# A change to a kernel

A Trainium2 kernel in raw Bass. Each change is traced through the code before it is run; then its result is given, and at the end why.

## The inputs

From the reference program:

~~~python
D_MODEL = 1024
BATCH = 1
SEQ = 2048
DEPTH = 1
CONV_WIDTH = D_MODEL // 2
CONV_KERNEL = 31
SSM_WIDTH = D_MODEL // 2
SSM_GROUP = 16
SSM_GROUPS = SSM_WIDTH // SSM_GROUP
SSM_STATE = 64
FFN_HIDDEN = ((8 * D_MODEL + 3 * 256 - 1) // (3 * 256)) * 256
IN_COLS = 2 * CONV_WIDTH + SSM_WIDTH + 2 * D_MODEL
N_MOD = 6
EPS = 1e-6
DT_MIN = 1e-3
DT_MAX = 1e-1
kernel_name = "hybrid_conv_s5_gated_block"
_drawn_inputs = setup_inputs
def setup_inputs(seed: int = 0) -> dict:
    key = jax.random.key(seed)
    ks = jax.random.split(key, 32)
    f32 = jnp.float32
    L, D, G, P, H = DEPTH, D_MODEL, SSM_GROUPS, SSM_STATE, SSM_GROUP
    def nrm(k, shape, fan_in):
        return jax.random.normal(k, shape, f32) * fan_in ** -0.5
    def gain(k, shape):
        return 1.0 + 0.05 * jax.random.normal(k, shape, f32)
    n_idx = jnp.arange(P, dtype=f32)
    a_re = -0.5 + 0.01 * jax.random.normal(ks[8], (L, G, P), f32)
    a_im = math.pi * n_idx[None, None, :] + 0.01 * jax.random.normal(ks[9], (L, G, P), f32)
    log_dt = jax.random.uniform(ks[10], (L, G), f32, math.log(DT_MIN), math.log(DT_MAX))
    return {
        "x": jax.random.normal(ks[0], (BATCH, SEQ, D), f32),
        "c": jax.random.normal(ks[1], (BATCH, D), f32),
        "w_ada": nrm(ks[2], (L, D, N_MOD * D), D) * 0.5,
        "b_ada": 0.02 * jax.random.normal(ks[3], (L, N_MOD * D), f32),
        "norm1_g": gain(ks[4], (L, D)),
        "w_in": nrm(ks[5], (L, D, IN_COLS), D),
        "conv_w": nrm(ks[6], (L, CONV_KERNEL, CONV_WIDTH), CONV_KERNEL),
        "conv_b": 0.02 * jax.random.normal(ks[7], (L, CONV_WIDTH), f32),
        "conv_ln_g": gain(ks[11], (L, CONV_WIDTH)),
        "conv_ln_b": 0.02 * jax.random.normal(ks[12], (L, CONV_WIDTH), f32),
        "conv_proj": nrm(ks[13], (L, CONV_WIDTH, D), CONV_WIDTH),
        "ssm_a_re": a_re,
        "ssm_a_im": a_im,
        "ssm_b_re": nrm(ks[14], (L, G, P, H), 2 * H),
        "ssm_b_im": nrm(ks[15], (L, G, P, H), 2 * H),
        "ssm_c_re": nrm(ks[16], (L, G, H, P), P),
        "ssm_c_im": nrm(ks[17], (L, G, H, P), P),
        "ssm_d": jax.random.normal(ks[18], (L, SSM_WIDTH), f32),
        "ssm_log_dt": log_dt,
        "ssm_glu": nrm(ks[19], (L, SSM_WIDTH, 2 * D), SSM_WIDTH),
        "w_out": nrm(ks[20], (L, D, D), D),
        "norm2_g": gain(ks[21], (L, D)),
        "w_ffn_in": nrm(ks[22], (L, D, 2 * FFN_HIDDEN), D),
        "w_ffn_out": nrm(ks[23], (L, FFN_HIDDEN, D), FFN_HIDDEN),
        "final_g": gain(ks[24], (D,)),
    }
def setup_inputs(seed=0):
    import zlib
    import numpy as np
    out = dict(_drawn_inputs(seed))
    spreads = {}
    factors = {'b_ada': 3.234,
     'norm1_g': 8.0,
     'conv_b': 8.0,
     'conv_ln_g': 8.0,
     'conv_ln_b': 25.82,
     'ssm_a_re': 64.0,
     'ssm_a_im': 64.0,
     'ssm_b_re': 64.0,
     'ssm_b_im': 64.0,
     'ssm_c_re': 64.0,
     'ssm_c_im': 64.0,
     'ssm_log_dt': 64.0,
     'norm2_g': 3.82}
    for name, (base, spread) in spreads.items():
        noise = np.random.default_rng([zlib.crc32(name.encode()), seed]).standard_normal(out[name].shape)
        drawn = base * np.exp(spread * noise) if base else spread * noise
        out[name] = __import__('jax').numpy.asarray(drawn.astype(out[name].dtype))
    for name, factor in factors.items():
        out[name] = (out[name] * factor).astype(out[name].dtype)
    return out
~~~

## The kernel

This version passes the check below. Parts that the changes do not touch are left out, as marked.

~~~python
from contextlib import ExitStack
import numpy as np
import concourse.bass as bass
from concourse import mybir
ALU = mybir.AluOpType
ACT = mybir.ActivationFunctionType
F32 = mybir.dt.float32
F32R = mybir.dt.float32r
BF16 = mybir.dt.bfloat16
I32 = mybir.dt.int32
P = 128
EPS = 1e-6
class Steps:
    def __init__(self, sem, phases):
        self.sem, self.at, self.base, self.per, self.names = sem, {}, {}, {}, {}
# ... lines 16 to 28 left out
    def step(self, phase, name):
        want = self.names[phase][self.next[phase]]
        assert want == name, f"{phase}: {name} where {want} stands"
        self.next[phase] += 1
        return self.sem, 1
    def after(self, phase, b, name, it=0):
        at, width = self.at[phase, name]
        return self.sem, self.base[phase] + at + b * self.per[phase] + it * width
    def before(self, phase, b, name, it=0):
        at, width = self.at[phase, name]
# ... lines 39 to 41 left out
        return self.sem, v + b * self.per[phase] + (0 if it is None else it * width)
    def start(self, phase, b):
        return self.sem, self.base[phase] + b * self.per[phase]
# ... lines 45 to 47 left out
def build(nc, x, c, w_ada, b_ada, norm1_g, w_in, conv_w, conv_b, conv_ln_g, conv_ln_b, conv_proj,
          ssm_a_re, ssm_a_im, ssm_b_re, ssm_b_im, ssm_c_re, ssm_c_im, ssm_d, ssm_log_dt, ssm_glu,
          w_out, norm2_g, w_ffn_in, w_ffn_out, final_g, out):
    SEQ, D = x.shape[1], x.shape[2]
    TAPS, CW = conv_w.shape[1], conv_w.shape[2]
    G, NST, HG = ssm_b_re.shape[1:]
# ... lines 54 to 58 left out
    KD = D // P
# ... lines 60 to 62 left out
    T = P // HG
    NC = TB // T
    GQ = 512 // NC
    NQ = G // GQ
    GT = P // HG
    HALO = TAPS - 1
# ... lines 69 to 74 stand in the diff
    o_ssm, o_gl = 2 * CW, 2 * CW + SW
    MIX_CHUNKS = [("in", o_ssm + m * P) for m in range(KS)]
# ... lines 77 to 79 left out
    for p in range(KD // 2):
        MIX_CHUNKS += [("glu", 2 * p * P), ("glu", D + 2 * p * P)]
# ... lines 82 to 91 left out
    vk_d = nc.dram_tensor("vk_scratch", (P, G, 2, P), F32).ap()
    x_d, out_d = x[0], out[0]
# ... lines 94 to 99 left out
    ada_d = w_ada[0].rearrange("(k p) n -> p k n", p=P)
    with ExitStack() as ctx:
        cursor = [(nc.sbuf_base + 63) // 64 * 64]
        def place(name, shape, dtype=F32, at=None):
            size = int(np.prod(shape[1:])) * (2 if dtype == BF16 else 4)
            off = cursor[0] if at is None else at
            t = nc.alloc_sbuf_tensor_at(name, list(shape), dtype, offset=off)
            if at is None:
                cursor[0] = (off + size + 63) // 64 * 64
            return t
        raw_at = cursor[0]
# ... lines 111 to 121 left out
        g2b = place("g2b", [P, D])
        ident = place("ident", [P, P])
# ... lines 124 to 129 left out
        nsign = place("nsign", [P, 1])
        mod = place("mod", [P, 4 * KD])
        vt = place("vt", [P, 6 * KD + 3 * KD + 3 * KC])
        bmod, c_in, ng = vt[:, 0:6 * KD], vt[:, 6 * KD:7 * KD], vt[:, 7 * KD:9 * KD]
        cvec = vt[:, 9 * KD:].rearrange("p (a k) -> p a k", a=3)
        scale = [place(f"scale{n}", [P, KD]) for n in range(2)]
# ... lines 136 to 139 left out
        g1b = place("g1b", [P, D])
# ... lines 141 to 169 left out
        cursor[0] = end_kept
        u8 = place("u8", [P, G, NC])
        wst = place("wst", [P, G, NC + 1])
        cursor[0] = over
# ... lines 174 to 178 left out
        cursor[0] = kept
        vm = place("vm", [P, G, T + 1, HG])
        wm = place("wm", [P, G, T, HG])
        kst = place("kst", [HG, G, T, HG])
        bx1 = place("bx1", [P, G, HG])
        bx2 = place("bx2", [P, G, HG])
        b1 = place("b1", [P, G, HG])
        b2 = place("b2", [P, G, HG])
# ... lines 187 to 193 stand in the diff
        sv = place("sv", [P, 12, G])
        iota_i = place("iota_i", [P, NC + 1], I32)
        iota_f = place("iota_f", [P, NC + 1])
        cact = place("cact", [P, KD])
# ... lines 198 to 209 stand in the diff
        ktmp = place("ktmp", [P, NC + 1, G])
        jarg = place("jarg", [P, 2, T + 1, G])
        jtmp = place("jtmp", [P, T + 1, G])
        assert cursor[0] <= tr_at
        bank = [ctx.enter_context(nc.psum_tensor(f"bank{i}", [P, 512], F32)) for i in range(8)]
        Z, Q = [0, 1, 2, 3], [4, 5, 6, 7]
        def sem(name):
            return ctx.enter_context(nc.semaphore(name))
        R = range
        norm_act = ["ns0", "ns1", "ns2", "ns3", "nsd"]
        norm_dve = ["nms", "nr", "nx0", "nx1", "nx2", "nx3"]
        h_steps = [f"h{k}" for k in R(KD)]
# ... lines 222 to 241 left out
        for f in R(2):
# ... lines 243 to 252 stand in the diff
        act_mix = [f"us{m}" for m in R(KS)] + [f"ug{m}" for m in R(KC)] + [f"S{q}" for q in R(NQ)]
# ... lines 254 to 257 left out
        act_mix += ["zb0", "zb1"] + [f"sq{m}" for m in R(KC)] + ["zb2", "zb3", "lsd"] + norm_act
# ... lines 259 to 265 stand in the diff
            ("ffn", NB, [(act_loop, FI), (act_out, 1)])])
        CUT = [0, 7, 8, 26, TAPS]
        taps = lambda n: [f"c{t}_{m}" for t in R(CUT[n], CUT[n + 1]) for m in R(KC)]
# ... lines 269 to 290 left out
        vec = Steps(sem("vector_done"), [
# ... lines 292 to 324 left out
        def bank_free(phase, b, n, it=0):
            use = [m for m in order[phase] if plan.get((phase, m)) == plan[phase, n]]
            j = use.index(n)
            if j and not (n in pe_loop):
                who, step = reader(phase, use[j - 1]) if use[j - 1][:2] != "fg" else (scal, "fs" + use[j - 1][2])
                last = FI - 1 if use[j - 1] in pe_loop else 0
                return who.after(phase, b, step, last)
            if n in pe_loop:
                who, step = (scal, "fs" + n[2]) if n[:2] == "fg" else (vec, "fm" + n[2])
                return who.before(phase, b, step, it)
            who, step = reader(phase, use[-1])
            return who.before(phase, b, step, None)
        raw_in = [sem(f"raw_in{s}") for s in R(RAW)]
        hi_done = sem("hi_done")
        split_done = sem("split_done")
        ssm_in = [sem(f"ssm_in{s}") for s in R(3)]
        xs_in = sem("xs_in")
        uz_out, u8_in, y_out, yz_in = sem("uz_out"), sem("u8_in"), sem("y_out"), sem("yz_in")
        xr_in = [sem(f"xr_in{s}") for s in R(4)]
        x2_out = [sem(f"x2_out{s}") for s in R(4)]
# ... lines 345 to 356 stand in the diff
        for s in pe_mix:
# ... lines 358 to 361 left out
        assert n == NMIX
# ... lines 363 to 372 left out
        def _(dve):
            v = nc.vector
            def link(ins, name=None):
                mark["n"] = mark.get("n", 0) + 1
                ins.then_inc(pro_v, 1)
                dve.wait_ge(pro_v, mark["n"])
                if name:
                    mark[name] = mark["n"]
            dve.wait_ge(consts, 9)
# ... lines 382 to 402 left out
            def split(hi, lo, src, steps, phase, b, it=0):
                v.tensor_copy(hi, src).then_inc(*vec.step(phase, steps[0]))
                wait_self(phase, b, steps[0], it)
                v.tensor_tensor(lo, src, hi.bitcast(F32), ALU.subtract).then_inc(*vec.step(phase, steps[1]))
            def norm_scale(phase, b):
                dve.wait_ge(*scal.after(phase, b, "ns3"))
                v.tensor_scalar(ss[:], ss[:], 1.0 / D, EPS, ALU.mult, ALU.add).then_inc(*vec.step(phase, "nms"))
                dve.wait_ge(*scal.after(phase, b, "nsd"))
                v.reciprocal(rs[:], sd[:]).then_inc(*vec.step(phase, "nr"))
                wait_self(phase, b, "nr")
                for i in R(TT):
                    v.tensor_scalar(xs[:, i, :], xs[:, i, :], rs[:, i:i + 1], None, ALU.mult)\
                        .then_inc(*vec.step(phase, f"nx{i}"))
# ... lines 416 to 445 stand in the diff
            link(v.tensor_tensor(lg, dt, ar, ALU.mult))
            link(v.tensor_tensor(jexp[:], iota_f[:, 0:T + 1].unsqueeze(2).broadcast_to([P, T + 1, G]),
                                 lg.unsqueeze(1).broadcast_to([P, T + 1, G]), ALU.mult))
# ... lines 449 to 468 stand in the diff
            e_r, e_i = jer[:, 1, :], jei[:, 1, :]
            link(v.tensor_scalar(nr, e_r, -1.0, None, ALU.add))
            link(v.tensor_tensor(t0, ar, ar, ALU.mult))
            link(v.tensor_tensor(t1, ai, ai, ALU.mult))
            link(v.tensor_tensor(den, t0, t1, ALU.add))
# ... lines 474 to 476 left out
            link(v.tensor_tensor(qr, t0, t1, ALU.add))
# ... lines 478 to 480 left out
            link(v.tensor_tensor(qi, t0, t1, ALU.subtract))
# ... lines 482 to 487 stand in the diff
                                        op0=ALU.mult, op1=ALU.add))
            link(v.tensor_tensor(b2[:], bx2[:], by_h(qr), ALU.mult))
# ... lines 490 to 507 stand in the diff
            link(v.tensor_tensor(kst[:, :, 0, :], kst[:, :, 0, :], ddiag[:], ALU.add), "kst")
            with dve.Fori(0, NB) as b:
# ... lines 510 to 513 left out
                def conv(part):
                    for t in R(CUT[part], CUT[part + 1]):
                        for m in R(KC):
                            src = uc[:, m, t:t + TB]
                            w = cwt[:, m, t:t + 1]
                            if t == 0:
                                wait_self("mix", b, f"u{m}")
                                ins = v.tensor_scalar(yc[:, m, :], src, w, cvec[:, 0, m:m + 1], ALU.mult, ALU.add)
                            else:
                                wait_self("mix", b, f"c{t - 1}_{m}")
                                ins = v.scalar_tensor_tensor(out=yc[:, m, :], in0=src, scalar=w, in1=yc[:, m, :],
                                                             op0=ALU.mult, op1=ALU.add)
                            ins.then_inc(*vec.step("mix", f"c{t}_{m}"))
# ... lines 527 to 631 left out
            with dve.Fori(0, NB) as b:
# ... lines 633 to 651 left out
                for f in R(2):
                    for i in R(TT):
# ... lines 654 to 659 left out
                        part = x3[:, i, f * HALF:(f + 1) * HALF]
                        v.tensor_tensor(part, part, dt_[i][:], ALU.add).then_inc(*vec.step("ffn", f"pb{f}{i}"))
                dve.wait_ge(*scal.after("ffn", b, f"fq{TT - 1}"))
                v.tensor_scalar(ss[:], ss[:], 1.0 / D, EPS, ALU.mult, ALU.add).then_inc(*vec.step("ffn", "fms"))
# ... lines 664 to 671 left out
        def _(act):
# ... lines 673 to 684 left out
            def load_small():
                for n, (re, im) in enumerate(((ssm_c_re, ssm_c_im), (ssm_c_im, ssm_c_re))):
                    flat = lambda a: a[0].rearrange("g h p -> (g h) p").rearrange("(t q) p -> q t p", q=P)
                    yield act.dma_start(cx[:, n, :, 0:NST], flat(re))
                    yield act.dma_start(cx[:, n, :, NST:], flat(im))
                for half in R(2):
                    rows = slice(half * NST, (half + 1) * NST)
                    for dst, src in ((bx1, (ssm_b_re, ssm_b_im)[half]), (bx2, (ssm_b_im, ssm_b_re)[half])):
# ... lines 693 to 700 stand in the diff
                mark["vectors"] += 16
            def load_xs(src, row):
                for i in R(TT):
                    act.dma_start(xs[:, i, :], src[bass.ds(row + i * P, P), :]).then_inc(xs_in, 16)
            def norm_stats(phase, b, n_loads):
                act.wait_ge(xs_in, n_loads)
                for i in R(TT):
                    if i:
                        act.wait_ge(*scal.after(phase, b, f"ns{i - 1}"))
                    s.activation(junk[:], xs[:, i, :], ACT.Square, accum_out=ss[:, i:i + 1])\
                        .then_inc(*scal.step(phase, f"ns{i}"))
                act.wait_ge(*vec.after(phase, b, "nms"))
                s.activation(sd[:], ss[:], ACT.Sqrt).then_inc(*scal.step(phase, "nsd"))
            def h_tile(phase, b, k, slot, which, free):
                act.wait_ge(*tensor.after(phase, b, f"h{k}"))
                if free:
# ... lines 717 to 732 stand in the diff
            s.activation(jei[:], jarg[:, 0, :, :], ACT.Sin).then_inc(*scal.step("pro", "sj"))
            s.activation(jer[:], jarg[:, 1, :, :], ACT.Sin, bias=half_pi[:, 0:1]).then_inc(*scal.step("pro", "cj"))
# ... lines 735 to 740 stand in the diff
                h_tile("pro", 0, k, k % 4, 0, vec.after("pro", 0, f"hl{k - 4}") if k >= 4 else None)
            for n in R(8):
                act.wait_ge(*tensor.after("pro", 0, f"wt{n}"))
                s.activation(wm[:, 4 * n:4 * n + 4, :, :].rearrange("p g s h -> p (g s h)"), bank[n % 4][:], ACT.Copy)\
                    .then_inc(*scal.step("pro", f"wt{n}"))
            for n in R(8):
                act.wait_ge(*tensor.after("pro", 0, f"kk{n}"))
                s.activation(kst[:, 4 * n:4 * n + 4, :, :].rearrange("p g s h -> p (g s h)"), bank[n % 4][0:HG, :],
                             ACT.Copy).then_inc(*scal.step("pro", f"kk{n}"))
            act.wait_ge(*scal.after("pro", 0, "wt7"))
            act.dma_start(wt_d, wm[:].rearrange("p g s h -> p g (s h)")).then_inc(mat_out, 16)
            act.wait_ge(pro_v, mark["vm"])
            act.dma_start(vk_d[:, :, 0, :], vm[:, :, 1:, :].rearrange("p g s h -> p g (s h)")).then_inc(mat_out, 16)
            act.wait_ge(pro_v, mark["kst"])
            for t in R(T):
                rows = vk_d[t * HG:(t + 1) * HG, :, 1, :]
                act.dma_start(rows[:, :, t * HG:], kst[:, :, 0:T - t, :].rearrange("p g s h -> p g (s h)"))\
                    .then_inc(mat_out, 16)
                if t:
# ... lines 760 to 765 stand in the diff
                                 bank[plan["mix", f"us{m}"]][:].rearrange("p (c s) -> p c s", s=T), ACT.Copy)\
# ... lines 767 to 770 left out
                for t in R(T):
# ... lines 772 to 781 left out
                def gate(i):
                    act.wait_ge(*tensor.after("mix", b, f"gl{i}"))
                    dst = (sg_c if i < KD else sg_s)[:, i % KD, :]
                    s.activation(dst, bank[plan["mix", f"gl{i}"]][:], ACT.Sigmoid).then_inc(*scal.step("mix", f"gl{i}"))
# ... lines 786 to 885 left out
        def _(pe):
            t = nc.tensor
            pe.wait_ge(consts, 9)
            pe.wait_ge(vectors_in, mark["vectors"])
# ... lines 890 to 915 stand in the diff
                    pe.wait_ge(*bank_free(phase, b, f"h{k}"))
                if k == 0:
                    pe.wait_ge(*vec.after(phase, b, f"nx{TT - 1}"))
                for i in R(TT):
# ... lines 920 to 934 stand in the diff
                for j in R(4):
# ... lines 936 to 942 stand in the diff
                for j in R(4):
                    g = 4 * n + j
# ... lines 945 to 951 stand in the diff
                t.matmul(dst, wh, xl, start=False, stop=False)
                return t.matmul(dst, wl, xh, start=False, stop=last)
            with pe.Fori(0, NB) as b:
# ... lines 955 to 959 left out
                def layer(name, ws, first_col, width, kt, xh, xl):
                    pe.wait_ge(*bank_free("mix", b, name))
                    hi = w_hi[ws][:].rearrange("p (k n) -> p k n", n=width)
                    lo = w_lo[ws][:].rearrange("p (k n) -> p k n", n=width)
                    for k in R(kt):
                        ins = three(bank[plan["mix", name]][:], hi[:, k, first_col:first_col + P],
                                    lo[:, k, first_col:first_col + P], xh[:, k, :], xl[:, k, :], k == 0, k == kt - 1)
                    ins.then_inc(*tensor.step("mix", name))
# ... lines 968 to 977 left out
                    layer(f"us{m}", next_chunk(), 0, P, KD, h_hi, h_lo)
# ... lines 979 to 984 stand in the diff
                    pe.wait_ge(*bank_free("mix", b, f"S{q}"))
                    for j in R(GQ):
                        ins = t.matmul(bank[plan["mix", f"S{q}"]][:, j * NC:(j + 1) * NC], mat[:, j, :],
                                       u8[:, q * GQ + j, :], start=True, stop=True)
                    ins.then_inc(*tensor.step("mix", f"S{q}"))
# ... lines 990 to 1005 left out
                for q in R(NQ):
                    pe.wait_ge(*vec.after("mix", b, f"Ds{q}"))
                    pe.wait_ge(*bank_free("mix", b, f"Y{q}"))
                    for half in R(2):
                        mat = next_ssm()[:].rearrange("p (g a n) -> p g a n", g=GQ // 2, a=2)
                        for j in R(GQ // 2):
                            g = q * GQ + half * (GQ // 2) + j
                            dst = bank[plan["mix", f"Y{q}"]][:, (g % GQ) * NC:(g % GQ + 1) * NC]
                            t.matmul(dst, mat[:, j, 0, :], wst[:, g, 0:NC], start=True, stop=False)
                            ins = t.matmul(dst, mat[:, j, 1, :], u8[:, g, :], start=False, stop=True)
# ... lines 1016 to 1022 left out
                def mean(name, src):
                    pe.wait_ge(*bank_free("mix", b, name))
                    for m in R(KC):
                        ins = t.matmul(bank[plan["mix", name]][:], mean_w[:], src[:, m, :], start=(m == 0),
# ... lines 1027 to 1077 left out
            with pe.Fori(0, NB) as b:
                with pe.Fori(0, FI) as it:
                    for n, name in enumerate(pe_loop):
# ... lines 1081 to 1083 left out
                        for k in R(KD):
                            cols = slice(k * P, (k + 1) * P)
                            ins = three(bank[plan["ffn", name]][:], w_hi[ws][:, cols], w_lo[ws][:, cols],
# ... lines 1087 to 1097 left out
                for f in R(2):
                    for j in R(KF // 2):
                        slot = next_chunk()
                        for kk in R(2):
                            k = 2 * j + kk
                            for i in R(TT):
                                if k == 0:
                                    pe.wait_ge(*bank_free("ffn", b, f"p{f}{i}"))
                                dst = bank[plan["ffn", f"p{f}{i}"]][:]
                                cols = slice(i * P, (i + 1) * P)
# ... lines 1108 to 1110 left out
                                ins = t.matmul(dst, hid_hi[:, k, cols], w_lo[slot][:, wcols], start=False,
                                               stop=(k == KF - 1))
                                if k == KF - 1:
                                    ins.then_inc(*tensor.step("ffn", f"p{f}{i}"))
                        if j < KF // 2 - 1:
                            ins.then_inc(*tensor.step("ffn", f"fc{f}_{j}"))
# ... lines 1117 to 1120 left out
        def _(pool):
            g = nc.gpsimd
            g.memset(ident[:], 0.0).then_inc(consts, 1)
            g.memset(turn[:], 0.0).then_inc(consts, 1)
            pool.wait_ge(consts, 2)
            g.affine_select(out=ident[:], in_=ident[:], compare_op=ALU.not_equal, fill=1.0, base=0,
                            pattern=[[-1, P]], channel_multiplier=1).then_inc(consts, 1)
            g.affine_select(out=turn[:], in_=turn[:], compare_op=ALU.not_equal, fill=1.0, base=-NST,
                            pattern=[[-1, P]], channel_multiplier=1).then_inc(consts, 1)
            pool.wait_ge(consts, 4)
            g.affine_select(out=turn[:], in_=turn[:], compare_op=ALU.not_equal, fill=-1.0, base=NST,
                            pattern=[[-1, P]], channel_multiplier=1).then_inc(consts, 1)
            g.iota(iota_i[:], pattern=[[1, NC + 1]], base=0, channel_multiplier=0).then_inc(consts, 1)
            g.memset(sign[:], 1.0).then_inc(split_done, 1)
            g.memset(nsign[:], -1.0).then_inc(split_done, 1)
            g.memset(zero1[:], 0.0).then_inc(split_done, 1)
            g.memset(eps1[:], EPS).then_inc(x2_out[0], 1)
            g.memset(half_pi[:], float(np.pi / 2)).then_inc(x2_out[1], 1)
# ... lines 1139 to 1149 stand in the diff
                    first = b * NMIX
                    pool.wait_ge(raw_in[n % RAW], 16 * (b * (NMIX // RAW) + n // RAW + 1))
# ... lines 1152 to 1156 left out
                    src, hi, lo = raw[n % RAW], w_hi[n % SPL], w_lo[n % SPL]
                    g.tensor_tensor(hi[:], src[:], zeros, ALU.add).then_inc(hi_done, 1)
                    pool.wait_ge(hi_done, first + n + 1)
                    g.tensor_tensor(lo[:], src[:], hi[:].bitcast(F32), ALU.subtract).then_inc(split_done, 1)
            with pool.Fori(0, NB) as b:
                for n in R(NFFN):
# ... lines 1163 to 1172 left out
                    src, hi, lo = raw[n % RAW], w_hi[n % SPL], w_lo[n % SPL]
                    g.tensor_tensor(hi[:], src[:], zeros, ALU.add).then_inc(hi_done, 1)
                    pool.wait_ge(hi_done, first + n + 1)
# ... lines 1176 to 1188 stand in the diff
                if key[0] == "in":
                    d, src = dst[:].rearrange("p (k n) -> p k n", n=P), win_d[:, :, key[1]:key[1] + P]
                elif key[0] in ("proj", "glu"):
                    d = dst[:].rearrange("p (k n) -> p k n", n=2 * P)
                    src = (proj_d if key[0] == "proj" else glu_d)[:, :, key[1]:key[1] + 2 * P]
                elif key[0] == "out":
                    d = dst[:].rearrange("p (k n) -> p k n", n=HALF)
                    src = wout_d[:, 2 * key[2]:2 * key[2] + 2, key[1] * HALF:(key[1] + 1) * HALF]
                elif key[0] == "fin":
                    d, src = dst[:].rearrange("p (k n) -> p k n", n=P), fin_d[:, :, key[1]:key[1] + P]
                else:
                    d = dst[:].rearrange("p (k n) -> p k n", n=HALF)
                    src = fout_d[:, 2 * key[2]:2 * key[2] + 2, key[1] * HALF:(key[1] + 1) * HALF]
# ... lines 1202 to 1208 stand in the diff
                    else:
                        sp.wait_ge(*tensor.start("mix", b))
# ... lines 1211 to 1214 left out
                        src = vk_d[:, m * GQ // 2:(m + 1) * GQ // 2, :, :].rearrange("p g a n -> p (g a n)")
# ... lines 1216 to 1221 stand in the diff
            with sp.Fori(0, NB) as b:
# ... lines 1223 to 1248 left out
~~~

## The check

Each version is built for the chip and then run in the instruction-level simulator with its race detector on. The run must end, and the outputs must be finite and agree with the reference within bounds. A version can fail by a data race, a semaphore race, a deadlock, NaN or inf, wrong values, a read of memory that it has not written, or a refusal by the build. The simulator fills memory that was never written with NaN and refuses most reads of bytes that still belong to an earlier tile.

## Change 1, to the kernel above

~~~diff
--- before.py
+++ after.py
@@ -69,6 +69,11 @@
     CH = 1024
     HALF = D // 2
     ADA = 3
+    SLABS = [("pe", k, h, r) for k in range(5) for h in range(2) for r in range(2)]
+    for n, at in enumerate((2, 7, 12, 17)):
+        SLABS.insert(at, ("pool", 5, n // 2, n % 2))
+    last_slab = lambda kind: SLABS.index(("pe", kind, 1, 1))
+    first_gate = last_slab(1) + 1
     RAW, SPL = 3, 2
     assert 2 * NST == P and KC == 4 and KS == 4 and KD == 8 and NQ == 4 and x.shape[0] == 1
     assert KF % 2 == 0 and GT == T
@@ -187,7 +192,9 @@
         c1 = place("c1", [P, G, HG])
         c2 = place("c2", [P, G, HG])
         cx = place("cx", [P, 2, 4, P])
+        ptmp_at = cursor[0]
         ptmp = place("ptmp", [P, G, HG])
+        modrow = place("modrow", [4, HALF], at=ptmp_at)
         jexp = place("jexp", [P, T + 1, G])
         jer = place("jer", [P, T + 1, G])
         jei = place("jei", [P, T + 1, G])
@@ -198,12 +205,15 @@
         dvec = place("dvec", [HG, G])
         zrow = place("zrow", [HG, P])
         cbc = place("cbc", [P, KD, P])
+        ones = place("ones", [P, P])
+        zc = place("zc", [P, KD, 7])
         ddiag = place("ddiag", [HG, G, HG])
         nat_v = place("nat_v", [6 * KD + 3 * KD + 3 * KC, P])
         nat_a = place("nat_a", [2 * G, P])
         nat_w = place("nat_w", [KC * TAPS, P])
         assert cursor[0] <= end_kept, (cursor[0], end_kept)
-        ada = [place(f"ada{s}", [P, KD, 256], at=raw_at + s * KD * 256 * 4) for s in range(ADA)]
+        ada = [place(f"ada{s}", [P, KD // 2, HALF], at=raw_at + s * KD * HALF * 2) for s in range(ADA)]
+        acc = place("acc", [P, 2, HALF], at=raw_at + ADA * KD * HALF * 2)
         bg = place("bg", [P, 2, D], at=dt_at)
         cursor[0] = h_at
         karg = place("karg", [P, 2, NC + 1, G])
@@ -243,10 +253,10 @@
             for j in R(KF // 2 - 1):
                 pe_out += [f"fc{f}_{j}"] + ([f"h{j - 1}"] if f == 0 and 1 <= j <= KD else [])
             pe_out += [f"p{f}{i}" for i in R(TT)]
-        ada_steps = lambda lo, hi: [f"ada{n}" for n in R(lo, hi)]
-        ADA_KINDS = [0, 1, 2, 3, 4, 5]
-        pe_pro = ["v0", "v1", "v2", "ct0", "ct1"] + ada_steps(0, 8) + h_steps + ada_steps(8, 16)
-        pe_pro += [f"wt{n}" for n in R(8)] + ada_steps(16, 24) + [f"kk{n}" for n in R(8)]
+        ada_steps = lambda lo, hi: [f"ada{n}" for n in R(lo, hi) if SLABS[n][0] == "pe"]
+        pe_pro = ["v0", "v1", "v2"] + ada_steps(0, first_gate) + ["mt", "ct0", "ct1"] + h_steps
+        pe_pro += [f"wt{n}" for n in R(8)] + ada_steps(first_gate, len(SLABS)) + ["mt2", "sg0", "sg1"]
+        pe_pro += [f"kk{n}" for n in R(8)]
         tensor = Steps(sem("tensor_done"), [
             ("pro", 1, [(pe_pro, 1)]), ("mix", NB, [(pe_mix, 1)]), ("mid", 1, [(h_steps, 1)]),
             ("ffn", NB, [(pe_loop, FI), (pe_out, 1)])])
@@ -259,7 +269,7 @@
         act_mix += ["si0", "si1", "zb4", "zb5", "si2", "si3", "zb6", "zb7"] + h_steps
         act_loop = ["fs0", "fs1"]
         act_out = norm_act + h_steps + [f"fq{i}" for i in R(TT)] + ["fsd"]
-        act_pro = ["cs", "dt"] + norm_act + ["ej", "m8", "sj", "cj", "sk", "ck"] + h_steps
+        act_pro = ["cs", "dt", "ej", "m8", "sj", "cj", "sk", "ck"] + norm_act + h_steps
         act_pro += [f"wt{n}" for n in R(8)] + [f"kk{n}" for n in R(8)]
         scal = Steps(sem("scalar_done"), [
             ("pro", 1, [(act_pro, 1)]), ("mix", NB, [(act_mix, 1)]), ("mid", 1, [(norm_act + h_steps, 1)]),
@@ -345,12 +355,15 @@
         x3_in, final_out = sem("x3_in"), sem("final_out")
         vectors_in = sem("vectors_in")
         small_in = sem("small_in")
+        bg_in = sem("bg_in")
         consts = sem("consts")
         ada_in = [sem(f"ada_in{s}") for s in R(ADA)]
-        ada_done = sem("ada_done")
+        acc_done = sem("acc_done")
+        acc_link = sem("acc_link")
         pro_v = sem("prologue_vector")
         mat_out = sem("mat_out")
         fg_in = sem("fg_in")
+        SMALL_LOADS = 4 + 4 + 1
         mark = {}
         chunk_no = {}
         n = 0
@@ -416,30 +429,28 @@
             def h_split(phase, b, k):
                 dve.wait_ge(*scal.after(phase, b, f"h{k}"))
                 split(h_hi[:, k, :], h_lo[:, k, :], tr[k % 4][:], hh(k), phase, b)
-            def modulation(n):
-                kind, part = divmod(n, 4)
-                kind = ADA_KINDS[kind]
-                dve.wait_ge(*tensor.after("pro", 0, f"ada{n}"))
-                if kind in (2, 5):
-                    cols = slice(part * 256, (part + 1) * 256)
-                    v.tensor_tensor((g1b if kind == 2 else g2b)[:, cols], bank[4 + n % 4][:, 0:256],
-                                    bg[:, kind // 3, cols], ALU.add).then_inc(ada_done, 1)
-                    return
-                col = (kind if kind < 2 else kind - 1) * KD + part * 2
-                v.tensor_tensor(mod[:, col:col + 2], bank[4 + n % 4][:, 0:2],
-                                bmod[:, kind * KD + part * 2:kind * KD + part * 2 + 2], ALU.add).then_inc(ada_done, 1)
-                if part == 3 and kind in (1, 4):
-                    which = kind // 4
-                    dve.wait_ge(ada_done, n + 1)
-                    link(v.tensor_scalar(scale[which][:], mod[:, (2 * which + 1) * KD:(2 * which + 2) * KD],
-                                         1.0, None, ALU.add))
-                    link(v.tensor_tensor(scale[which][:], scale[which][:], ng[:, which * KD:(which + 1) * KD],
-                                         ALU.mult), f"scale{which}")
+            def scale_of(which):
+                link(v.tensor_scalar(scale[which][:], mod[:, (2 * which + 1) * KD:(2 * which + 2) * KD],
+                                     1.0, None, ALU.add))
+                link(v.tensor_tensor(scale[which][:], scale[which][:], ng[:, which * KD:(which + 1) * KD],
+                                     ALU.mult), f"scale{which}")
+            def shift_and_scale(which):
+                dve.wait_ge(*tensor.after("pro", 0, f"ada{last_slab((1, 4)[which])}"))
+                link(v.tensor_copy(modrow[:], bank[5][0:4, :]), f"modrow{which}")
+                dve.wait_ge(*tensor.after("pro", 0, ("mt", "mt2")[which]))
+                by_row = lambda a: a.rearrange("p (r j) -> p r j", j=4)
+                link(v.tensor_tensor(by_row(mod[:, 2 * which * KD:2 * (which + 1) * KD]),
+                                     bank[6][:, 0:16].rearrange("p (j r) -> p r j", j=4),
+                                     by_row(bmod[:, 3 * which * KD:(3 * which + 2) * KD]), ALU.add))
+                scale_of(which)
             dve.wait_ge(*tensor.after("pro", 0, "v2"))
             nv = 6 * KD + 3 * KD + 3 * KC
             link(v.tensor_copy(sv[:, 0:2, :].rearrange("p a g -> p (a g)"), bank[0][:, 0:2 * G]))
             link(v.tensor_copy(vt[:], bank[1][:, 0:nv]), "vt")
             link(v.tensor_copy(cwt[:].rearrange("p m t -> p (m t)"), bank[2][:, 0:KC * TAPS]))
+            dve.wait_ge(*scal.after("pro", 0, "cs"))
+            link(v.tensor_copy(zc[:, :, 3], cact[:]), "zc")
+            link(v.tensor_copy(cbc[:], cact[:].unsqueeze(2).broadcast_to([P, KD, P])), "cbc")
             ar, ai, dt, th, lg, ph, t0, t1 = (sv[:, n, :] for n in R(8))
             qr, qi, nr, den = (sv[:, n, :] for n in R(8, 12))
             dve.wait_ge(*scal.after("pro", 0, "dt"))
@@ -449,20 +460,10 @@
             link(v.tensor_tensor(th, dt, ai, ALU.mult))
             reduce_angle(th, th, t0)
             angles(jarg, jtmp, th, T + 1, "jargs")
-            dve.wait_ge(*tensor.after("pro", 0, "ct1"))
             flat2 = lambda a: a[:].rearrange("p a b -> p (a b)")
-            link(v.tensor_scalar(flat2(c1), bank[3][:], nsign[:, 0:1], None, ALU.mult))
-            link(v.tensor_scalar(flat2(c2), bank[4][:], -1.0, None, ALU.mult), "cc")
-            norm_scale("pro", 0)
             link(v.tensor_scalar(ph, th, float(T), None, ALU.mult))
             reduce_angle(ph, ph, t0)
             angles(karg, ktmp, ph, NC + 1, "kargs")
-            dve.wait_ge(*scal.after("pro", 0, "cs"))
-            link(v.tensor_copy(cbc[:], cact[:].unsqueeze(2).broadcast_to([P, KD, P])), "cbc")
-            for n in R(8):
-                modulation(n)
-            for k in R(KD):
-                h_split("pro", 0, k)
             dve.wait_ge(*scal.after("pro", 0, "cj"))
             link(v.tensor_tensor(jer[:], jexp[:], jer[:], ALU.mult))
             link(v.tensor_tensor(jei[:], jexp[:], jei[:], ALU.mult))
@@ -482,6 +483,7 @@
             link(v.tensor_tensor(qi, qi, den, ALU.mult))
             def by_h(a):
                 return a.unsqueeze(2).broadcast_to([P, G, HG])
+            dve.wait_ge(small_in, SMALL_LOADS * 16)
             link(v.tensor_tensor(b1[:], bx1[:], by_h(qr), ALU.mult))
             link(v.tensor_tensor(ptmp[:], bx2[:], by_h(qi), ALU.mult))
             link(v.scalar_tensor_tensor(out=flat2(b1), in0=flat2(ptmp), scalar=sign[:, 0:1], in1=flat2(b1),
@@ -490,18 +492,32 @@
             link(v.tensor_tensor(ptmp[:], bx1[:], by_h(qi), ALU.mult))
             link(v.scalar_tensor_tensor(out=flat2(b2), in0=flat2(b2), scalar=sign[:, 0:1], in1=flat2(ptmp),
                                         op0=ALU.mult, op1=ALU.subtract))
+            norm_scale("pro", 0)
+            shift_and_scale(0)
+            dve.wait_ge(*tensor.after("pro", 0, "ct1"))
+            link(v.tensor_scalar(flat2(c1), bank[3][:], nsign[:, 0:1], None, ALU.mult))
+            link(v.tensor_scalar(flat2(c2), bank[4][:], -1.0, None, ALU.mult), "cc")
             for s in R(T):
                 j = T - 1 - s
                 link(v.tensor_tensor(wm[:, :, s, :], b1[:], by_h(jer[:, j, :]), ALU.mult))
                 link(v.tensor_tensor(ptmp[:], b2[:], by_h(jei[:, j, :]), ALU.mult))
                 link(v.tensor_tensor(wm[:, :, s, :], wm[:, :, s, :], ptmp[:], ALU.add), "wm" if s == T - 1 else None)
-                modulation(8 + s)
+            for k in R(KD):
+                h_split("pro", 0, k)
             for j in R(T + 1):
                 link(v.tensor_tensor(vm[:, :, j, :], c1[:], by_h(jer[:, j, :]), ALU.mult))
                 link(v.tensor_tensor(ptmp[:], c2[:], by_h(jei[:, j, :]), ALU.mult))
                 link(v.tensor_tensor(vm[:, :, j, :], vm[:, :, j, :], ptmp[:], ALU.add), "vm" if j == T else None)
-                if j < T:
-                    modulation(16 + j)
+            dve.wait_ge(bg_in, 32)
+            for h in R(2):
+                cols = slice(h * HALF, (h + 1) * HALF)
+                dve.wait_ge(*tensor.after("pro", 0, f"ada{SLABS.index(('pe', 2, h, 1))}"))
+                link(v.tensor_tensor(g1b[:, cols], bank[(4, 7)[h]][:], bg[:, 0, cols], ALU.add), f"g1b{h}")
+            shift_and_scale(1)
+            for h in R(2):
+                cols = slice(h * HALF, (h + 1) * HALF)
+                dve.wait_ge(*tensor.after("pro", 0, f"sg{h}"))
+                link(v.tensor_tensor(g2b[:, cols], bank[6 + h][:], bg[:, 1, cols], ALU.add), "g2b")
             link(v.tensor_tensor(ddiag[:], ident[0:HG, 0:HG].unsqueeze(1).broadcast_to([HG, G, HG]),
                                  dvec[:].unsqueeze(2).broadcast_to([HG, G, HG]), ALU.mult))
             dve.wait_ge(*scal.after("pro", 0, "kk7"))
@@ -693,8 +709,6 @@
                         yield act.dma_start(dst[rows, :, :], src[0].rearrange("g p h -> p g h"))
                 with nc.allow_non_contiguous_dma(reason="the skip's diagonal, 512 values"):
                     yield act.dma_start(dvec[:], ssm_d[0].rearrange("(g h) -> h g", h=HG))
-                for n, off in enumerate((2 * D, 5 * D)):
-                    yield act.dma_start(bg[:, n, :], b_ada[0][off:off + D].partition_broadcast(P))
             mark["vectors"] = mark["small"] = 0
             for ins in load_vectors():
                 ins.then_inc(vectors_in, 16)
@@ -717,16 +731,18 @@
                     act.wait_ge(*free)
                 s.activation(tr[slot][:], bank[plan[phase, f"h{k}"]][:], ACT.Identity, scale=scale[which][:, k:k + 1],
                              bias=mod[:, 2 * which * KD + k:2 * which * KD + k + 1]).then_inc(*scal.step(phase, f"h{k}"))
-            load_xs(x_d, 0)
             for ins in load_small():
                 ins.then_inc(small_in, 16)
                 mark["small"] += 16
+            assert mark["small"] == SMALL_LOADS * 16
+            load_xs(x_d, 0)
+            for n, off in enumerate((2 * D, 5 * D)):
+                act.dma_start(bg[:, n, :], b_ada[0][off:off + D].partition_broadcast(P)).then_inc(bg_in, 16)
             act.wait_ge(consts, 9)
             act.wait_ge(pro_v, mark["vt"])
             s.activation(cact[:], c_in, ACT.Silu).then_inc(*scal.step("pro", "cs"))
             act.wait_ge(vectors_in, mark["vectors"])
             s.activation(sv[:, 2, :], sv[:, 2, :], ACT.Exp).then_inc(*scal.step("pro", "dt"))
-            norm_stats("pro", 0, 64)
             act.wait_ge(pro_v, mark["jargs"])
             s.activation(jexp[:], jexp[:], ACT.Exp).then_inc(*scal.step("pro", "ej"))
             s.activation(mag_t[:], sv[:, 4, :], ACT.Exp, scale=float(T)).then_inc(*scal.step("pro", "m8"))
@@ -735,6 +751,7 @@
             act.wait_ge(pro_v, mark["kargs"])
             s.activation(sin_t[:], karg[:, 0, :, :], ACT.Sin).then_inc(*scal.step("pro", "sk"))
             s.activation(cos_t[:], karg[:, 1, :, :], ACT.Sin, bias=half_pi[:, 0:1]).then_inc(*scal.step("pro", "ck"))
+            norm_stats("pro", 0, 64)
             act.wait_ge(pro_v, mark["scale0"])
             act.wait_ge(*scal.after("pro", 0, "ck"))
             for k in R(KD):
@@ -760,6 +777,7 @@
                     act.dma_start(rows[:, :, 0:t * HG],
                                   zrow[:, 0:t * HG].unsqueeze(1).broadcast_to([HG, G, t * HG])).then_inc(mat_out, 16)
             with act.Fori(0, NB) as b:
+                act.wait_ge(mat_out, 16 * (2 + 2 * T - 1))
                 for m in R(KS):
                     act.wait_ge(*tensor.after("mix", b, f"us{m}"))
                     s.activation(uz[:, m, :, :].rearrange("p s c -> p c s"),
@@ -890,26 +908,21 @@
             for n, src in enumerate((nat_a, nat_v, nat_w)):
                 rows = src.shape[0]
                 t.transpose(bank[n][:, 0:rows], src[:], ident[0:rows, 0:rows]).then_inc(*tensor.step("pro", f"v{n}"))
-            pe.wait_ge(small_in, mark["small"])
-            for n in R(2):
-                for j in R(4):
-                    ins = t.transpose(bank[3 + n][:, j * P:(j + 1) * P], cx[:, n, j, :], ident[:])
-                ins.then_inc(*tensor.step("pro", f"ct{n}"))
             def modulation(lo, hi):
                 for n in R(lo, hi):
+                    who, kind, half, rows = SLABS[n]
+                    if who != "pe":
+                        continue
                     pe.wait_ge(ada_in[n % ADA], 16 * (n // ADA + 1))
-                    if n >= 4:
-                        pe.wait_ge(ada_done, n - 3)
-                    dst, slab = bank[4 + n % 4], ada[n % ADA]
-                    if ADA_KINDS[n // 4] in (2, 5):
-                        for k in R(KD):
-                            ins = t.matmul(dst[:, 0:256], cbc[:, k, :], slab[:, k, :], start=(k == 0),
-                                           stop=(k == KD - 1))
-                    else:
-                        for j in R(2):
-                            for k in R(KD):
-                                ins = t.matmul(dst[:, j:j + 1], slab[:, k, j * P:(j + 1) * P], cact[:, k:k + 1],
-                                               start=(k == 0), stop=(k == KD - 1))
+                    for j in R(KD // 2):
+                        k = rows * KD // 2 + j
+                        if kind == 2:
+                            ins = t.matmul(bank[(4, 7)[half]][:], cbc[:, k, :], ada[n % ADA][:, j, :],
+                                           start=(k == 0), stop=(k == KD - 1))
+                        else:
+                            r = 2 * (kind % 3) + half
+                            ins = t.matmul(bank[5][0:4, :], zc[:, k, 3 - r:7 - r], ada[n % ADA][:, j, :],
+                                           start=(r == 0 and k == 0), stop=(r == 3 and k == KD - 1))
                     ins.then_inc(*tensor.step("pro", f"ada{n}"))
             def transposes(phase, b, k, free=True):
                 if free:
@@ -920,15 +933,24 @@
                     ins = t.transpose(bank[plan[phase, f"h{k}"]][:, i * P:(i + 1) * P], xs[:, i, k * P:(k + 1) * P],
                                       ident[:])
                 ins.then_inc(*tensor.step(phase, f"h{k}"))
+            pe.wait_ge(pro_v, mark["zc"])
+            modulation(0, first_gate)
+            def modulation_by_feature(which):
+                pe.wait_ge(pro_v, mark[f"modrow{which}"])
+                for j in R(4):
+                    ins = t.transpose(bank[6][:, 4 * j:4 * j + 4], modrow[:, j * P:(j + 1) * P], ident[0:4, 0:4])
+                ins.then_inc(*tensor.step("pro", ("mt", "mt2")[which]))
+            modulation_by_feature(0)
+            pe.wait_ge(small_in, mark["small"])
+            for n in R(2):
+                for j in R(4):
+                    ins = t.transpose(bank[3 + n][:, j * P:(j + 1) * P], cx[:, n, j, :], ident[:])
+                ins.then_inc(*tensor.step("pro", f"ct{n}"))
             pe.wait_ge(pro_v, mark["cc"])
-            pe.wait_ge(*scal.after("pro", 0, "cs"))
-            modulation(0, 8)
             for k in R(KD):
                 if k >= 4:
                     pe.wait_ge(*scal.after("pro", 0, f"h{k - 4}"))
                 transposes("pro", 0, k, free=False)
-            pe.wait_ge(pro_v, mark["cbc"])
-            modulation(8, 16)
             pe.wait_ge(pro_v, mark["wm"])
             for n in R(8):
                 pe.wait_ge(*scal.after("pro", 0, f"wt{n - 4}" if n >= 4 else f"h{4 + n}"))
@@ -936,7 +958,14 @@
                     ins = t.transpose(bank[n % 4][:, j * P:(j + 1) * P],
                                       wm[:, 4 * n + j, :, :].rearrange("p s h -> p (s h)"), ident[:])
                 ins.then_inc(*tensor.step("pro", f"wt{n}"))
-            modulation(16, 24)
+            pe.wait_ge(pro_v, mark["cbc"])
+            modulation(first_gate, len(SLABS))
+            modulation_by_feature(1)
+            pe.wait_ge(acc_done, 4)
+            pe.wait_ge(pro_v, mark["scale1"])
+            for h in R(2):
+                t.matmul(bank[6 + h][:], ones[:], acc[:, h, :], start=True, stop=True)\
+                    .then_inc(*tensor.step("pro", f"sg{h}"))
             pe.wait_ge(pro_v, mark["vm"])
             for n in R(8):
                 pe.wait_ge(*scal.after("pro", 0, f"kk{n - 4}" if n >= 4 else f"wt{4 + n}"))
@@ -945,7 +974,6 @@
                     ins = t.matmul(bank[n % 4][0:HG, j * P:(j + 1) * P], b1[:, g, :],
                                    vm[:, g, 0:T, :].rearrange("p s h -> p (s h)"), start=True, stop=True)
                 ins.then_inc(*tensor.step("pro", f"kk{n}"))
-            pe.wait_ge(ada_done, 24)
             pe.wait_ge(*vec.after("pro", 0, f"hl{KD - 1}"))
             def three(dst, wh, wl, xh, xl, first, last):
                 t.matmul(dst, wh, xh, start=first, stop=False)
@@ -979,6 +1007,7 @@
                 for m in R(KC):
                     layer(f"ua{m}", next_chunk(), 0, P, KD, h_hi, h_lo)
                     layer(f"ug{m}", next_chunk(), 0, P, KD, h_hi, h_lo)
+                pe.wait_ge(pro_v, mark["g2b"])
                 pe.wait_ge(u8_in, 16 * T * (b + 1))
                 for q in R(NQ):
                     mat = next_ssm()[:].rearrange("p (g n) -> p g n", g=GQ)
@@ -1139,11 +1168,34 @@
             g.memset(mean_w[:], 1.0 / CW).then_inc(x2_out[2], 1)
             g.memset(carry[:], 0.0).then_inc(x2_out[3], 1)
             g.memset(zrow[:], 0.0).then_inc(final_out, 1)
+            g.memset(ones[:], 1.0)
+            g.memset(zc[:], 0.0)
             g.memset(uc[:, :, 0:HALO], 0.0).then_inc(consts, 1)
             pool.wait_ge(consts, 7)
             g.memset(sign[0:NST, :], -1.0)
             g.memset(nsign[0:NST, :], 1.0).then_inc(consts, 1)
             g.tensor_copy(iota_f[:], iota_i[:]).then_inc(consts, 1)
+            pool.wait_ge(*scal.after("pro", 0, "cs"))
+            pool.wait_ge(consts, 9)
+            mine = [n for n in R(len(SLABS)) if SLABS[n][0] == "pool"]
+            ops = 0
+            def add(out, a, b_):
+                pool.wait_ge(acc_link, ops)
+                return g.tensor_tensor(out, a, b_, ALU.add)
+            for i, n in enumerate(mine):
+                _, kind, half, rows = SLABS[n]
+                slab, a = ada[n % ADA], acc[:, half, :]
+                pool.wait_ge(ada_in[n % ADA], 16 * (n // ADA + 1))
+                g.tensor_tensor(slab[:], slab[:], cact[:, rows * KD // 2:(rows + 1) * KD // 2].unsqueeze(2)
+                                .broadcast_to([P, KD // 2, HALF]), ALU.mult).then_inc(acc_link, 1)
+                ops += 1
+                for j in R(1 if rows == 0 else 0, KD // 2):
+                    ins = add(a, slab[:, j - 1, :] if j == 1 and rows == 0 else a, slab[:, j, :])
+                    if j < KD // 2 - 1:
+                        ins.then_inc(acc_link, 1)
+                        ops += 1
+                ins.then_inc(acc_done, 1)
+                pool.wait_ge(acc_done, i + 1)
             zeros = zero1[:, 0:1].broadcast_to([P, CH])
             with pool.Fori(0, NB) as b:
                 for n in R(NMIX):
@@ -1176,13 +1228,17 @@
                     g.tensor_tensor(lo[:], src[:], hi[:].bitcast(F32), ALU.subtract).then_inc(split_done, 1)
         @block.sync
         def _(sp):
-            for n in R(24):
-                if n >= ADA:
+            of_pool_so_far = 0
+            for n, (who, kind, half, rows) in enumerate(SLABS):
+                if n >= ADA and SLABS[n - ADA][0] == "pe":
                     sp.wait_ge(*tensor.after("pro", 0, f"ada{n - ADA}"))
-                col = ADA_KINDS[n // 4] * D + n % 4 * 256
-                sp.dma_start(ada[n % ADA][:], ada_d[:, :, col:col + 256]).then_inc(ada_in[n % ADA], 16)
-            sp.wait_ge(*tensor.after("pro", 0, "ada23"))
-            sp.wait_ge(ada_done, 24)
+                elif n >= ADA:
+                    of_pool_so_far += 1
+                    sp.wait_ge(acc_done, of_pool_so_far)
+                col = kind * D + half * HALF
+                sp.dma_start(ada[n % ADA][:], ada_d[:, rows * KD // 2:(rows + 1) * KD // 2, col:col + HALF])\
+                    .then_inc(ada_in[n % ADA], 16)
+            sp.wait_ge(*tensor.after("pro", 0, "sg1"))
             def load(n, key, number):
                 dst = raw[n % RAW]
                 sp.wait_ge(split_done, number + 1)
@@ -1202,7 +1258,6 @@
                 sp.dma_start(d, src).then_inc(raw_in[n % RAW], 16)
             with sp.Fori(0, NB) as b:
                 ssm_user = [f"S{q}" for q in R(NQ)] + [f"Y{q}" for q in R(NQ) for _ in R(2)]
-                sp.wait_ge(mat_out, 16 * (2 + 2 * T - 1))
                 def load_ssm(n):
                     if n >= 3:
                         sp.wait_ge(*tensor.after("mix", b, ssm_user[n - 3]))
@@ -1216,6 +1271,8 @@
                     sp.dma_start(ssm_m[n % 3][:], src).then_inc(ssm_in[n % 3], 16)
                 ahead = {8: [0, 1, 2], 13: [3, 4, 5], 20: [6, 7], 21: [8, 9], 22: [10, 11]}
                 for n, key in enumerate(MIX_CHUNKS):
+                    if n == min(ahead):
+                        sp.wait_ge(mat_out, 16 * (2 + 2 * T - 1))
                     for m in ahead.get(n, []):
                         load_ssm(m)
                     load(n, key, b * NMIX + n)
~~~

### Trace

1. Hunks in the diff's order:
- `SLABS`, `last_slab` and `first_gate` replace a 24-step list.
- `modrow` aliases `ptmp`; `ones` and `zc` are new; `ada` is reshaped; `acc` sits at `raw_at + ADA*KD*HALF*2`.
- The PE and ACT step lists are reordered.
- `bg_in`, `acc_done` and `acc_link` appear, `ada_done` goes, `SMALL_LOADS` = 9.
- DVE: `shift_and_scale` (banks 5, 6), `zc`, a later `norm_scale`, gates from banks 4, 7, 6, 7.
- ACT: load order, later `norm_stats`, a `mat_out` wait in the mix loop.
- PE: new `modulation`, transposes `mt`/`mt2`, `sg0`/`sg1`, a wait on `g2b` inside the mix.
- Pool: two memsets and the kind-5 products.
- SP: slab loop, end wait on `sg1`, `mat_out` wait moved to chunk 8.

2. SLABS by hand. Twenty PE entries with inserts at 2, 7, 12, 17 give 24: indices 0, 1, 3, 4 are kind 0; 5, 6, 8, 9 kind 1; 10, 11, 13, 14 kind 2; 15, 16, 18, 19 kind 3; 20 to 23 kind 4. `last_slab(1)` = 9 and `first_gate` = 10. PE emits v0..v2, ada below 10, mt, ct0, ct1, h, wt, ada from 10, mt2, sg0, sg1, kk, which equals `pe_pro`. ACT emits cs, dt, ej, m8, sj, cj, sk, ck, norm, h, matching `act_pro`. The name assertion holds.

3. Slab slots. SP loads 0, 1, 2 freely. Slab 3 waits `ada0`, slab 5 waits `acc_done` 1 (slab 2), slab 10 waits 2, slab 15 waits 3, slab 20 waits 4 (slab 17). Slab 23 waits `ada20` and reaches `ada_in[2]` = 16*8, PE's threshold. Each slot's semaphore has one load in flight, since the next load waits for the consumer of the last. Does Pool need anything late? It waits for `cs`, `consts` 9 and its slab, so no cycle arises.

4. Pool arithmetic. For rows 0: product raises `acc_link` to 1; j=1 waits 1 and writes slab0+slab1, raising it to 2; j=2 raises it to 3; j=3 raises `acc_done`. For rows 1, j=0..3 add to `acc`, every add waiting for its predecessor's count. `pool.wait_ge(acc_done, i + 1)` closes each slab. The operands are fp32 and lie in SBUF; GpSimd cannot access PSUM. The `ones` matmul then sums partitions into every row, waiting for `acc_done` 4.

5. Are `ones` and `zc` visible, having no increment? The `uc` memset behind them carries one. The Trainium skill's GPSIMD page says every Q7 core starts the next instruction only after its own share of the last, and completion needs all eight cores. So the `uc` increment covers both memsets. DVE and PE wait `consts` 9 before touching them.

6. Bank 5. The window `zc[:, k, 3 - r:7 - r]` puts cact in column r and zeros elsewhere, so row r gets its product and the other rows add zero. `start` is true only at r=0, k=0 (slab 0 or 15), `stop` at r=3, k=7 (slab 9 or 23). No other group opens in bank 5. The PSUM page's warning about two open groups in one bank is not met: gates use banks 4 and 7. The slab-15 restart follows `modrow0`, which PE waited for before `mt`.

7. Columns. Transpose j writes bank 6 columns 4j+r. DVE reads them as (r, j) and writes mod column 4r+j, which is kind*8 + half*4 + j. With which=1 the range is 16:32 and `bmod` 24:40, kinds 3 and 4. One input is PSUM, one SBUF, so the one-PSUM-input rule is kept.

8. `modrow` over `ptmp`: both are 2048 bytes. modrow0 is written after the linked b2 work. The next `ptmp` write is in the wm loop, after DVE waited `mt`. modrow1 comes after the vm loop, and no `ptmp` write follows. Closed.

9. Banks 3, 4, 6, 7. `ct1` in bank 4 is read by "cc", which PE awaits before the h transposes and the gates. `mt` in bank 6 is read before `scale0`; mt2 waits `modrow1`, later on DVE. sg0 and sg1 wait `scale1`, which follows the g1b reads of 4 and 7 and the mt2 read of 6.

10. Inputs. `load_small` yields 4+4+1 = 9, so DVE's new wait of 144 is the full total and covers bx1, bx2 and dvec. `bg` has its own 32. `dve.wait_ge(bg_in, 32)` precedes both gate adds.

11. Deadlock in the new order. DVE reaches kargs on `cs` and `dt`; ACT runs through ck and then norm_stats, waiting only on loads and earlier stages; DVE gives nms, and sd returns. `ada9` needs only `zc`, SP and Pool. PE's `ct` follows `mt`; DVE's "cc" follows ct1; the h transposes follow cc and nx3; ACT's h4 awaits hl0, issued after wm. PE's wt awaits h4..h7. No cycle.

12. `acc` spans raw_at+24576 to 28672. Raw and the split buffers come to 7 tiles of 4096, also 28672; their placement is left out. If they lie there, the first raw load waits `sg1`, so PE has finished with ada and acc. Pool splits follow raw_in. The growth before `end_kept` is 512+224 bytes; the total cannot be formed.

13. `mat_out` moved: can mix writes hit wm, vm or kst while DMAs read them? 2+2*8-1 = 17 DMAs, and ACT waits for all before its first `us` copy. Printed convolution writes wait on `u{m}`; the lines producing `u` are left out, but gating by ug goes through ACT. ssm loads follow SP's wait at chunk 8. The kst DMAs wait `mark["kst"]`, after every gate add on DVE, so ACT's mix also follows g2b.

14. Removed `pe.wait_ge(ada_done, 24)`: the replacement, `pe.wait_ge(pro_v, mark["g2b"])`, stands after the us, ua and ug layers. Could one of those write bank 6 or 7 while DVE still reads sg0 or sg1? PE leaves kk without waiting for g2b, and raw chunks need only sg1. `bank_free` at b=0 looks at scal or vec, whose prologue counts do not include links. So safety needs the first users of banks 6 and 7 to stand at S or later, or behind an ACT read. The `plan` lines are left out. The question stays open; S onward is covered by the printed wait.

15. Other moved aliases: karg and jarg lie at `h_at`, while h_split waits ACT's h steps, issued after the ck wait. `junk` is written later than before; its address is left out.

16. Weighing: counts, step order, accumulation flags and aliases all close. The riskiest new access is PE's mix writing of banks 6 and 7 against the g2b reads, closed by the `mark["g2b"]` wait provided us, ua and ug avoid those banks first. The remaining danger is a data race there, then a space assertion. The forecast is a pass.

Verdict before the run: it passes the check (chance of passing: 69 in 100).

### Result

The version failed with a data race.

~~~text
PsumBankConflict: PSUM bank conflict (core 0): PE WRITE(bank0) and the earlier Activation READ(bank0) both use PSUM bank 0, partitions 0-31, and nothing orders them: the earlier instruction is Activation instruction #65 and engine PE is only synchronized with Activation instructions through #64.
Prior Instruction I-1979 : ACT Activation wait:S[tensor_done]>=50 out=[dt.float32@kst_119_set+2048:[[4096, 16], [1, 512]]] in=[dt.float32@bank0_set:[[512, 16], [1, 512]], 0, 1, 0] func=ActivationFunctionType.Copy  update:S[scalar_done]++1
Current Instruction I-3060 :  PE Matmult wait:S[vector_done]>=R[PE_tmp_3057] out=[dt.float32@bank0_set:[[512, 128], [1, 512]]] in=[dt.float32r@h_hi_56_set:[[4096, 128], [1, 512]], dt.float32r@w_hi0_52_set:[[1024, 128], [1, 128]]] start_tensor_calc=True stop_tensor_calc=False tile_size=(128, 128) tile_position=(0, 0) 
~~~

## Trying a fix

The Activation read waits for `tensor_done` >= 50. Recounted, 3 `v`, 8 ada, `mt`, 2 `ct`, 8 `h`, 8 `wt`, 12 ada, `mt2` and 2 `sg` make 45, so 50 is `kk4`, copied from bank 0. The PE write is evidently the mix's first matmul, `us0`. PE's last wait on ACT, before `kk7`, is for `kk3`, so the copies of `kk4` to `kk7` are unordered. Formerly SP waited for `mat_out` before every raw load, and those DMAs follow `kk7`. The move to chunk 8 removed that path: chunk 0 needs only `sg1`. PE must wait for `kk7` itself; restoring SP's early wait would undo the overlap. Step 14's open case is the same slip: DVE's `g2b` reads of banks 6 and 7 are awaited too late.

~~~diff
--- before.py
+++ after.py
@@ -976,4 +976,6 @@
                 ins.then_inc(*tensor.step("pro", f"kk{n}"))
             pe.wait_ge(*vec.after("pro", 0, f"hl{KD - 1}"))
+            pe.wait_ge(*scal.after("pro", 0, "kk7"))
+            pe.wait_ge(pro_v, mark["g2b"])
             def three(dst, wh, wl, xh, xl, first, last):
                 t.matmul(dst, wh, xh, start=first, stop=False)
~~~

The `kk7` count covers all four late Activation reads of banks 0 to 3, and the `g2b` mark covers the last DVE reads of banks 6 and 7, both before any mix matmul. Neither wait depends on PE's later work, so no cycle arises, and no count or space changes. The remaining risk is another ordering that SP's early `mat_out` wait gave, in left-out lines such as buffer placement or the mix's first DVE writes. A pass is likelier. Chance of passing: 85 in 100.

The patched version passed the check.

The run confirms that the patched version passes the check; it was not run on a chip. The `kk7` wait cures the fault and keeps SP's early loads. "PE must wait for `kk7` itself" is too strong: SP could wait for it before chunk 0. "Awaited too late" guesses at the left-out `plan` lines. The earlier `g2b` wait, tested by no run alone, orders DVE's gate reads before the first mix layers; whether those layers need it depends on the same left-out lines.

## Why change 1 failed

The deciding rule is in the Trainium skill's PSUM page: TensorE and ScalarE must not meet in one bank and quadrant. Before the change the order came indirectly, from SP's wait through the loads and Pool's split to PE. The new `act.wait_ge(mat_out, ...)` holds ACT, not PE. An overlap on a chip raises `PSUM_COLLISION` and mostly gives the copy wrong data; a matmul that writes before the copy reads leaves it overwritten data. No run shows how often either would happen.

The trace in hindsight. Step 13 went wrong. Its "`mat_out` moved" test asked only whether mix writes hit wm, vm or kst while the DMAs read them, and noted that the ssm loads still follow SP's wait. It never asked what that wait gave PE through load and split. Step 14 came close, "PE leaves kk without waiting for g2b, and raw chunks need only sg1", but applied it only to banks 6 and 7. Step 9 lists banks 3, 4, 6 and 7, and never visits the `kk` copies from `bank[n % 4]`.

Step 16 then ranked banks 6 and 7 as the riskiest. No run showed a conflict there. The patched version waits for `g2b` before the mix, so its pass leaves step 14's question about the first users of those banks unanswered. Step 12's growth of "512+224 bytes" leaves out the rounding to 64 bytes in `place`, which makes it 768; this did not decide the result.

To carry over. When a wait moves later in a load queue, list what every consumer of those loads got from it indirectly, PSUM reads of the preceding phase included, and check each engine's own last wait on those readers.
